# A change to a kernel

A Trainium2 kernel in Tile. Each change is traced through the code before it is run; then its result is given, and at the end why.

## The inputs

From the reference program:

~~~python
D_MODEL = 1024
BATCH = 1
SEQ = 512
DEPTH = 1
D_SC = 512
SC_KERNEL = 3
D_POOL = 512
POOL_WINDOWS = (2, 4, 8, 16)
N_POOL_GROUPS = 4
POOL_GROUP = D_POOL // N_POOL_GROUPS
POOL_OUT_GROUP = D_MODEL // N_POOL_GROUPS
D_CONF = 512
CONF_KERNEL = 31
N_DIFF_HEADS = 4
DIFF_HEAD_DIM = 64
D_DIFF_QK = N_DIFF_HEADS * 2 * DIFF_HEAD_DIM
D_DIFF_V = N_DIFF_HEADS * 2 * DIFF_HEAD_DIM
Q_BLOCK = 128
N_BRANCHES = 4
N_IN = 3 * D_SC + D_POOL + 2 * D_CONF + 2 * D_DIFF_QK + D_DIFF_V + N_BRANCHES * D_MODEL
D_FF = 2816
FFN_KERNEL = 3
EPS = 1e-6
kernel_name = "hybrid_parallel_gated_mixers"
_first_inputs = setup_inputs
_narrow_inputs = setup_inputs
~~~

The reference program's inputs, by name, type and shape:

~~~text
x: float32 [1, 512, 1024]
mix_norm: float32 [1, 1024]
w_in: float32 [1, 1024, 8704]
sc_conv: float32 [1, 3, 512]
sc_out: float32 [1, 512, 1024]
pool_w: float32 [1, 4, 128, 256]
pool_scale: float32 [1, 1024]
conf_conv: float32 [1, 31, 512]
conf_conv_b: float32 [1, 512]
conf_ln_g: float32 [1, 512]
conf_ln_b: float32 [1, 512]
conf_out: float32 [1, 512, 1024]
q_norm: float32 [1, 64]
k_norm: float32 [1, 64]
lambda_q1: float32 [1, 64]
lambda_k1: float32 [1, 64]
lambda_q2: float32 [1, 64]
lambda_k2: float32 [1, 64]
diff_subln: float32 [1, 128]
diff_out: float32 [1, 512, 1024]
w_o: float32 [1, 1024, 1024]
ffn_norm: float32 [1, 1024]
ffn_up: float32 [1, 1024, 5632]
ffn_conv: float32 [1, 3, 5632]
ffn_down: float32 [1, 2816, 1024]
~~~

## The kernel

This version passes the check below.

~~~python
import math
from contextlib import ExitStack
import concourse.bass as bass
import concourse.tile as tile
from concourse import mybir
from concourse._compat import with_exitstack
from concourse.masks import make_identity
F32 = mybir.dt.float32
F32R = mybir.dt.float32r
AF = mybir.ActivationFunctionType
ALU = mybir.AluOpType
AX = mybir.AxisListType
P = 128
T = 512
D = 1024
KD = D // P
HEADS = 4
HD = 64
DFF = 2816
NP = DFF // P
WINDOWS = (2, 4, 8, 16)
CK = 31
EPS = 1e-6
LAM_INIT = 0.8 - 0.6 * math.exp(0.0)
CW = 1024
TW = T + CK - 1
UPC = CW // P
AHEAD = 2
STEP = 14
TAP_UNITS = 330
LAG = 14
NEG = -1.0e30
COLS = {}
_n = 0
for _name, _w in (
    ("mix_norm", 8), ("ffn_norm", 8), ("sc_conv", 12), ("conf_conv", 4 * CK), ("conf_b", 4),
    ("ln_g", 4), ("ln_b", 4), ("pool_scale", 8), ("q_norm", 1), ("k_norm", 1), ("subln", 1),
    ("lam", 4 * HD), ("ffn_conv", 3 * 2 * NP),
):
    COLS[_name] = _n
    _n += _w
NCOLS = _n
@with_exitstack
def hybrid_layer_kernel(ctx: ExitStack, tc: tile.TileContext, xT: bass.AP, w: bass.AP, cols: bass.AP, out: bass.AP):
    nc = tc.nc
    const = ctx.enter_context(tc.tile_pool(name="const", bufs=1))
    big = ctx.enter_context(tc.tile_pool(name="big", bufs=1))
    wp = ctx.enter_context(tc.tile_pool(name="wp", bufs=3))
    mid = ctx.enter_context(tc.tile_pool(name="mid", bufs=44))
    tmp = ctx.enter_context(tc.tile_pool(name="tmp", bufs=10))
    sm = ctx.enter_context(tc.tile_pool(name="sm", bufs=2))
    psum = ctx.enter_context(tc.tile_pool(name="psum", bufs=8, space=bass.MemoryType.PSUM))
    def bank(name):
        return psum.tile([P, T], F32, tag="bank", name=name)
    def t2(name, dt=F32):
        return tmp.tile([P, TW], dt, tag="tmp", name=name)[:, :T]
    def m2(name, dt=F32R):
        return mid.tile([P, TW], dt, tag="mid", name=name)[:, :T]
    def padded(name, n, pool=tmp, tag="tmp"):
        t = pool.tile([P, TW], F32, tag=tag, name=name)
        nc.gpsimd.memset(t[:, :n], 0.0)
        return t
    chunks = []
    n_chunks = w.shape[0]
    def load_chunk(pieces=1):
        c = len(chunks)
        raw = wp.tile([P, CW], F32, tag="raw", name=f"wr{c}", bufs=2)
        nc.sync.dma_start(raw, w[c])
        hi = wp.tile([P, CW], F32R, tag="whi", name=f"wh{c}", bufs=3)
        lo = wp.tile([P, CW], F32R, tag="wlo", name=f"wl{c}", bufs=3)
        for i in range(pieces):
            s = slice(i * CW // pieces, (i + 1) * CW // pieces)
            nc.scalar.copy(hi[:, s], raw[:, s])
            nc.vector.tensor_tensor(out=lo[:, s], in0=raw[:, s], in1=hi[:, s].bitcast(F32), op=ALU.subtract)
        chunks.append((hi, lo))
    events = []
    state = {"unit": 0}
    def at(u, f):
        events.append((u, len(events), f))
        events.sort(key=lambda e: e[:2])
    def after(d, f):
        at(state["unit"] + d, f)
    def unit(width=1):
        u = state["unit"]
        state["unit"] += width
        while events and events[0][0] <= u:
            events.pop(0)[2]()
        c, o = divmod(u, UPC)
        while len(chunks) <= min(c + AHEAD, n_chunks - 1):
            load_chunk()
        s = slice(o * P, (o + width) * P)
        return chunks[c][0][:, s], chunks[c][1][:, s]
    def mm3(ps, a, b, start, stop):
        nc.tensor.matmul(ps, a[0], b[0], start=start, stop=False)
        nc.tensor.matmul(ps, a[0], b[1], start=False, stop=False)
        nc.tensor.matmul(ps, a[1], b[0], start=False, stop=stop)
    def project(ps, act):
        n = len(act)
        for k in range(n):
            mm3(ps, unit(), act[k], k == 0, k == n - 1)
    def project_pair(names, act):
        n = len(act)
        pss = [bank(x) for x in names]
        ws = [[] for _ in names]
        for i, ps in enumerate(pss):
            for k in range(n):
                ws[i].append(unit())
                if k < n - 1:
                    mm3(ps, ws[i][k], act[k], k == 0, False)
        for i, ps in enumerate(pss):
            mm3(ps, ws[i][n - 1], act[n - 1], n == 1, True)
        return pss
    def split(src, name, scale=None, dst=None):
        hi, lo = dst or (m2(name + "h"), m2(name + "l"))
        if scale is None:
            nc.scalar.copy(hi, src)
            nc.vector.tensor_tensor(out=lo, in0=src, in1=hi.bitcast(F32), op=ALU.subtract)
        else:
            nc.scalar.activation(hi, src, AF.Copy, scale=scale)
            nc.vector.scalar_tensor_tensor(
                out=lo, in0=src, scalar=scale, in1=hi.bitcast(F32), op0=ALU.mult, op1=ALU.subtract)
        return hi, lo
    def tsplit(src, name):
        return split(src, name, dst=(t2(name + "h", F32R), t2(name + "l", F32R)))
    colt = const.tile([P, NCOLS], F32, name="colt")
    def col(name, i=0, n=1):
        o = COLS[name] + i
        return colt[:, o:o + n]
    nc.sync.dma_start(colt[:, :16], cols[:, :16])
    xt = [m2(f"x{k}", F32) for k in range(KD)]
    raw = []
    def raw_in(k):
        nc.sync.dma_start(xt[k], xT[k])
        raw.append(split(xt[k], f"raw{k}", scale=col("mix_norm", k)))
    raw_in(0)
    load_chunk(2)
    raw_in(1)
    load_chunk(2)
    raw_in(2)
    raw_in(3)
    load_chunk(2)
    raw_in(4)
    raw_in(5)
    raw_in(6)
    raw_in(7)
    nc.sync.dma_start(colt[:, 16:], cols[:, 16:])
    ones32 = const.tile([P, P], F32, name="ones32")
    nc.gpsimd.memset(ones32, 1.0)
    ones = const.tile([P, P], F32R, name="ones")
    nc.gpsimd.tensor_copy(ones, ones32)
    epsc = const.tile([P, 1], F32, name="epsc")
    nc.gpsimd.memset(epsc, EPS)
    ident = const.tile([P, P], F32, name="ident")
    make_identity(nc, ident)
    mask = const.tile([P, T], F32, name="mask")
    nc.gpsimd.memset(mask, 0.0)
    nc.gpsimd.affine_select(
        out=mask[:, T - P:], in_=mask[:, T - P:], pattern=[[-1, P]], base=0, channel_multiplier=1,
        compare_op=ALU.is_ge, fill=NEG)
    inv = const.tile([P, 16], F32, name="inv")
    for i in range(15):
        nc.gpsimd.memset(inv[:, i:i + 1], 1.0 / (i + 1))
    half = const.tile([P, 32], F32, name="half")
    nc.gpsimd.memset(half, -0.5)
    od = [big.tile([P, HEADS, T], F32R, name=f"od{i}") for i in range(2)]
    hs = big.tile([P, KD, 2, T], F32R, name="hs")
    def rsqrt(ps, scale, dst, name):
        v = t2(name + "v")
        nc.scalar.activation(v, ps, AF.Identity, scale=scale, bias=epsc)
        s = t2(name + "s")
        nc.scalar.activation(s, v, AF.Sqrt)
        nc.vector.reciprocal(dst, s)
        nc.vector.tensor_tensor(out=s, in0=dst, in1=dst, op=ALU.mult)
        nc.vector.scalar_tensor_tensor(out=s, in0=s, scalar=-0.5, in1=v, op0=ALU.mult, op1=ALU.mult)
        nc.vector.scalar_tensor_tensor(out=dst, in0=s, scalar=1.5, in1=dst, op0=ALU.add, op1=ALU.mult)
        return dst
    def rsqrt_small(sums, scale, n, name):
        v = sm.tile([P, 32], F32, tag="rv", name=f"{name}v")
        nc.vector.tensor_scalar(out=v[:, :n], in0=sums, scalar1=scale, scalar2=EPS, op0=ALU.mult, op1=ALU.add)
        r = sm.tile([P, 32], F32, tag="rr", name=f"{name}r")
        nc.gpsimd.tensor_tensor(out=r[:, :n], in0=v[:, :n], in1=half[:, :n], op=ALU.pow)
        return r
    def colsum(total, name):
        a = tsplit(total, name)
        ps = bank(name)
        nc.tensor.matmul(ps, ones, a[0], start=True, stop=False)
        nc.tensor.matmul(ps, ones, a[1], start=False, stop=True)
        return ps
    def add_square(total, src, first, name):
        q = total if first else t2(name)
        nc.scalar.activation(q, src, AF.Square)
        if not first:
            nc.vector.tensor_tensor(out=total, in0=total, in1=q, op=ALU.add)
    rs = const.tile([P, T], F32, name="rs")
    total = const.tile([P, T], F32, name="total")
    glus = [padded(f"glu{j}", CK - 1, mid, "mid") for j in range(4)]
    def conf_glu(j, pa, pg):
        g = t2(f"g{j}")
        nc.vector.tensor_tensor(out=g, in0=pg, in1=rs, op=ALU.mult)
        nc.scalar.activation(g, g, AF.Sigmoid)
        nc.vector.tensor_tensor(out=g, in0=g, in1=rs, op=ALU.mult)
        nc.vector.tensor_tensor(out=glus[j][:, CK - 1:], in0=pa, in1=g, op=ALU.mult)
    first = [bank(f"ca{i}") for i in range(4)]
    for k in range(KD):
        for ps in first:
            mm3(ps, unit(), raw[k], k == 0, k == KD - 1)
    for k in range(KD):
        add_square(total, xt[k], k == 0, f"sq{k}")
    rsqrt(colsum(total, "ss1"), 1.0 / D, rs, "r1")
    conf_glu(0, *first[:2])
    conf_glu(1, *first[2:])
    h = []
    def norm(k):
        t = t2(f"hn{k}")
        nc.vector.scalar_tensor_tensor(
            out=t, in0=xt[k], scalar=col("mix_norm", k), in1=rs, op0=ALU.mult, op1=ALU.mult)
        h.append(split(t, f"h{k}", dst=(hs[:, k, 0, :], hs[:, k, 1, :])))
    for j in range(2, 4):
        pa, pg = bank(f"pa{j}"), bank(f"pg{j}")
        project(pa, raw)
        project(pg, raw)
        if j == 2:
            for k in range(KD):
                norm(k)
        conf_glu(j, pa, pg)
    acc31 = [None] * 4
    def tap(j, i):
        wc = col("conf_conv", j * CK + i)
        if i == 0:
            acc31[j] = m2(f"cacc{j}", F32)
            nc.vector.tensor_scalar(
                out=acc31[j], in0=glus[j][:, :T], scalar1=wc, scalar2=col("conf_b", j), op0=ALU.mult, op1=ALU.add)
        else:
            nc.vector.scalar_tensor_tensor(
                out=acc31[j], in0=glus[j][:, i:i + T], scalar=wc, in1=acc31[j], op0=ALU.mult, op1=ALU.add)
    def time_major(name):
        pss = [bank(f"{name}{t}") for t in range(4)]
        for k in range(KD):
            wk = unit(4)
            for t in range(4):
                a = (h[k][0][:, t * P:(t + 1) * P], h[k][1][:, t * P:(t + 1) * P])
                mm3(pss[t], a, wk, k == 0, k == KD - 1)
        return pss
    def grouped(a):
        return a.rearrange("p (g d) -> p g d", d=HD)
    def qk_norm(name, pss):
        sums = sm.tile([P, 4, 8], F32, tag="sums", name=f"{name}ss")
        for t in range(4):
            q = t2(f"{name}q{t}")
            nc.scalar.activation(q, pss[t], AF.Square)
            nc.vector.tensor_reduce(out=sums[:, t, :], in_=grouped(q), op=ALU.add, axis=AX.X)
        r = rsqrt_small(sums.rearrange("p t g -> p (t g)"), 1.0 / HD, 32, name)
        rows = []
        for t in range(4):
            n = m2(f"{name}n{t}", F32)
            nc.vector.tensor_tensor(
                out=grouped(n), in0=grouped(pss[t]),
                in1=r[:, t * 8:(t + 1) * 8].unsqueeze(2).broadcast_to([P, 8, HD]), op=ALU.mult)
            rows.append(n)
        return rows
    def qk_heads(name, rows, gain):
        heads = []
        for i in range(HEADS):
            pt = bank(f"{name}T{i}")
            for t in range(4):
                nc.tensor.transpose(pt[:, t * P:(t + 1) * P], rows[t][:, i * P:(i + 1) * P], ident)
            heads.append(split(pt, f"{name}h{i}", scale=gain))
        return heads
    qg = const.tile([P, 1], F32, name="qg")
    nc.vector.tensor_scalar(out=qg, in0=col("q_norm"), scalar1=HD ** -0.5, scalar2=None, op0=ALU.mult)
    og = const.tile([P, 1], F32, name="og")
    nc.vector.tensor_scalar(out=og, in0=col("subln"), scalar1=1.0 - LAM_INIT, scalar2=None, op0=ALU.mult)
    lamt = t2("lamt")[:, :2 * HD].rearrange("p (a d) -> p a d", d=HD)
    lv = col("lam", 0, 4 * HD).rearrange("p (a d) -> p a d", d=HD)
    for i in range(2):
        nc.vector.tensor_tensor(out=lamt[:, i, :], in0=lv[:, 2 * i, :], in1=lv[:, 2 * i + 1, :], op=ALU.mult)
    lam2 = sm.tile([P, 2], F32, tag="lam2", name="lam2")
    nc.vector.tensor_reduce(out=lam2, in_=lamt, op=ALU.add, axis=AX.X)
    lam = const.tile([P, 1], F32, name="lamc")
    qrows = qk_norm("q", time_major("q"))
    kps = time_major("k")
    qT = qk_heads("q", qrows, qg)
    krows = qk_norm("k", kps)
    vps = time_major("v")
    kT = []
    after(2, lambda: kT.extend(qk_heads("k", krows, col("k_norm"))))
    v = [split(vps[t], f"v{t}") for t in range(4)]
    nc.scalar.activation(lam2, lam2, AF.Exp)
    nc.vector.tensor_tensor(out=lam, in0=lam2[:, 0:1], in1=lam2[:, 1:2], op=ALU.subtract)
    nc.vector.tensor_scalar(out=lam, in0=lam, scalar1=LAM_INIT, scalar2=None, op0=ALU.add)
    po = [None] * 4
    def scores(i, hd):
        n = (i + 1) * P
        qs = slice(i * P, n)
        sc = [bank(f"sc{i}{hd}{m}") for m in range(2)]
        for a, b, s0, s1 in ((0, 0, True, False), (0, 1, False, False), (1, 0, False, True)):
            for m in range(2):
                r = slice(m * HD, (m + 1) * HD)
                nc.tensor.matmul(sc[m][:, :n], qT[hd][a][r, qs], kT[hd][b][r, :n], start=s0, stop=s1)
        st = sm.tile([P, 4], F32, tag="st", name=f"st{i}{hd}")
        ps = []
        for m in range(2):
            p = t2(f"p{i}{hd}{m}")
            nc.vector.tensor_tensor_reduce(
                out=p[:, :n], in0=sc[m][:, :n], in1=mask[:, T - n:], scale=-1.0, scalar=-NEG, op0=ALU.add, op1=ALU.min,
                accum_out=st[:, m:m + 1])
            nc.scalar.activation(
                p[:, :n], p[:, :n], AF.Exp, bias=st[:, m:m + 1], scale=-1.0, accum_out=st[:, 2 + m:3 + m])
            ps.append(p)
        nc.vector.reciprocal(st[:, 2:4], st[:, 2:4])
        nc.vector.tensor_tensor(out=st[:, 3:4], in0=st[:, 3:4], in1=lam, op=ALU.mult)
        nc.scalar.activation(ps[1][:, :n], ps[1][:, :n], AF.Copy, scale=st[:, 3:4])
        nc.vector.scalar_tensor_tensor(
            out=ps[0][:, :n], in0=ps[0][:, :n], scalar=st[:, 2:3], in1=ps[1][:, :n],
            op0=ALU.mult, op1=ALU.subtract)
        after(LAG, lambda: values(i, hd, ps[0]))
    def values(i, hd, a):
        n = (i + 1) * P
        pt = bank(f"aT{i}{hd}")
        for j in range(i + 1):
            js = slice(j * P, (j + 1) * P)
            nc.tensor.transpose(pt[:, js], a[:, js], ident)
        at_ = tuple(x[:, :n] for x in (t2(f"ah{i}{hd}", F32R), t2(f"al{i}{hd}", F32R)))
        split(pt[:, :n], "", dst=at_)
        after(4, lambda: weighted(i, hd, at_))
    def weighted(i, hd, at_):
        if hd == 0:
            po[i] = bank(f"o{i}")
        vs = slice(hd * P, (hd + 1) * P)
        for j in range(i + 1):
            js = slice(j * P, (j + 1) * P)
            mm3(po[i][:, vs], (at_[0][:, js], at_[1][:, js]), (v[j][0][:, vs], v[j][1][:, vs]), j == 0, j == i)
        if hd == HEADS - 1:
            q = t2(f"oq{i}")
            nc.scalar.activation(q, po[i], AF.Square)
            so = sm.tile([P, HEADS], F32, tag="so", name=f"so{i}")
            nc.vector.tensor_reduce(out=so, in_=q.rearrange("p (g d) -> p g d", d=P), op=ALU.add, axis=AX.X)
            r = rsqrt_small(so, 1.0 / P, HEADS, f"or{i}")
            nc.vector.tensor_tensor(
                out=q.rearrange("p (g d) -> p g d", d=P), in0=po[i].rearrange("p (g d) -> p g d", d=P),
                in1=r[:, :HEADS].unsqueeze(2).broadcast_to([P, HEADS, P]), op=ALU.mult)
            after(LAG, lambda: turn(i, q))
    def turn(i, o):
        pt = bank(f"oT{i}")
        for hd in range(HEADS):
            hs_ = slice(hd * P, (hd + 1) * P)
            nc.tensor.transpose(pt[:, hs_], o[:, hs_], ident)
        ts = slice(i * P, (i + 1) * P)
        split(pt.rearrange("p (g d) -> p g d", d=P), "", scale=og, dst=(od[0][:, :, ts], od[1][:, :, ts]))
    u0 = state["unit"] + 8
    for i in range(4):
        for hd in range(HEADS):
            at(u0 + STEP * (i * HEADS + hd), lambda i=i, hd=hd: scores(i, hd))
    taps = [(j, i) for j in range(4) for i in range(CK)]
    u1, u2 = state["unit"], state["unit"] + TAP_UNITS
    for n, (j, i) in enumerate(taps):
        at(u1 + (u2 - u1) * n // len(taps), lambda j=j, i=i: tap(j, i))
    ysc = []
    def sc_in(j):
        pc = bank(f"c{j}")
        project(pc, h)
        c = t2(f"cs{j}")
        nc.scalar.copy(c, pc)
        px = bank(f"x{j}")
        project(px, h)
        u = padded(f"u{j}", 2)
        nc.vector.tensor_tensor(out=u[:, 2:2 + T], in0=px, in1=c, op=ALU.mult)
        nc.scalar.activation(c, u[:, 2:2 + T], AF.Copy, scale=col("sc_conv", j * 3 + 2))
        for i in (1, 0):
            nc.vector.scalar_tensor_tensor(
                out=c, in0=u[:, i:i + T], scalar=col("sc_conv", j * 3 + i), in1=c, op0=ALU.mult, op1=ALU.add)
        pb = bank(f"b{j}")
        project(pb, h)
        nc.vector.tensor_tensor(out=c, in0=pb, in1=c, op=ALU.mult)
        ysc.append(split(c, f"ysc{j}"))
    ypool = []
    def pool_in(g):
        win = WINDOWS[g]
        pp = bank(f"pi{g}")
        project(pp, h)
        x = padded(f"px{g}", 16)
        nc.scalar.copy(x[:, 16:16 + T], pp)
        cur, w2 = x, 1
        while w2 < win:
            nxt = tmp.tile([P, TW], F32, tag="tmp", name=f"ps{g}_{w2}")
            lo = 2 * w2 - 1
            nc.gpsimd.tensor_tensor(
                out=nxt[:, lo:16 + T], in0=cur[:, lo:16 + T], in1=cur[:, lo - w2:16 + T - w2], op=ALU.add)
            cur, w2 = nxt, 2 * w2
        o = t2(f"po{g}")
        nc.vector.scalar_tensor_tensor(
            out=o, in0=cur[:, 16:16 + T], scalar=1.0 / win, in1=x[:, 16:16 + T], op0=ALU.mult, op1=ALU.subtract)
        n = win - 1
        e = sm.tile([P, 16], F32, tag="edge", name=f"pe{g}")
        nc.vector.tensor_tensor(out=e[:, :n], in0=cur[:, 16:16 + n], in1=inv[:, :n], op=ALU.mult)
        nc.vector.tensor_tensor(out=o[:, :n], in0=e[:, :n], in1=x[:, 16:16 + n], op=ALU.subtract)
        ypool.append(split(o, f"yp{g}"))
    for j in range(4):
        sc_in(j)
    for g in range(4):
        pool_in(g)
    acc = [None] * KD
    merged = []
    def gate(m, name, keep=False):
        pg = bank(f"gt{name}{m}")
        project(pg, h)
        g = m2(f"sg{name}{m}", F32) if keep else t2(f"sg{name}{m}")
        nc.scalar.activation(g, pg, AF.Sigmoid)
        return g
    def merge(m, py, g, scale=None, first=False, last=False):
        o = m2(f"acc{m}", F32) if first else g
        if scale is None:
            nc.vector.tensor_tensor(out=o, in0=py, in1=g, op=ALU.mult)
        else:
            nc.vector.scalar_tensor_tensor(out=o, in0=py, scalar=scale, in1=g, op0=ALU.mult, op1=ALU.mult)
        if first:
            acc[m] = o
        else:
            nc.vector.tensor_tensor(out=acc[m], in0=acc[m], in1=o, op=ALU.add)
        if last:
            merged.append(split(acc[m], f"mg{m}"))
    def mixed(m, name, act):
        py = bank(f"y{name}{m}")
        project(py, act)
        return py
    for m in range(KD):
        py = mixed(m, "s", ysc)
        merge(m, py, gate(m, "s"), first=True)
    for m in range(KD):
        py = mixed(m, "p", [ypool[m // 2]])
        merge(m, py, gate(m, "p"), scale=col("pool_scale", m))
    ydiff = [(od[0][:, i, :], od[1][:, i, :]) for i in range(HEADS)]
    for m in range(KD):
        py = mixed(m, "d", ydiff)
        merge(m, py, gate(m, "d"))
    yconf = []
    gates = []
    def norm_mean():
        t = t2("cm")
        nc.vector.tensor_tensor(out=t, in0=acc31[0], in1=acc31[1], op=ALU.add)
        for j in (2, 3):
            nc.vector.tensor_tensor(out=t, in0=t, in1=acc31[j], op=ALU.add)
        mu = colsum(t, "mu")
        for j in range(4):
            nc.vector.scalar_tensor_tensor(
                out=acc31[j], in0=mu, scalar=-1.0 / 512, in1=acc31[j], op0=ALU.mult, op1=ALU.add)
            add_square(total, acc31[j], j == 0, f"cv{j}")
    def norm_out():
        rl = rsqrt(colsum(total, "var"), 1.0 / 512, t2("rl"), "rl")
        for j in range(4):
            a = acc31[j]
            nc.vector.tensor_tensor(out=a, in0=a, in1=rl, op=ALU.mult)
            nc.scalar.activation(a, a, AF.Silu, scale=col("ln_g", j), bias=col("ln_b", j))
            yconf.append(split(a, f"yc{j}"))
    for m in range(KD):
        if m == 2:
            while events:
                events.pop(0)[2]()
            norm_mean()
        if m == 4:
            norm_out()
        gates.append(gate(m, "c", True))
    for m in range(KD):
        merge(m, mixed(m, "c", yconf), gates[m], last=True)
    x1 = []
    for m in range(KD):
        x1.append(m2(f"x1{m}", F32))
        nc.sync.dma_start(x1[m], xT[m])
    x2 = []
    def wo_out(m, ps):
        nc.vector.tensor_tensor(out=x1[m], in0=ps, in1=x1[m], op=ALU.add)
        x2.append(split(x1[m], f"x2{m}", scale=col("ffn_norm", m), dst=(hs[:, m, 0, :], hs[:, m, 1, :])))
        add_square(total, x1[m], m == 0, f"sr{m}")
    pss = project_pair(["wo0", "wo1"], merged)
    for m in range(2):
        wo_out(m, pss[m])
    for m in range(2, KD):
        ps = bank(f"wo{m}")
        project(ps, merged)
        wo_out(m, ps)
    acts = []
    def ffn_conv(ps, p, half):
        u = padded(f"f{p}{half}", 2)
        nc.vector.tensor_tensor(out=u[:, 2:2 + T], in0=ps, in1=rs, op=ALU.mult)
        c = t2(f"fc{p}{half}")
        o = (half * NP + p) * 3
        nc.scalar.activation(c, u[:, 2:2 + T], AF.Copy, scale=col("ffn_conv", o + 2))
        for i in (1, 0):
            nc.vector.scalar_tensor_tensor(
                out=c, in0=u[:, i:i + T], scalar=col("ffn_conv", o + i), in1=c, op0=ALU.mult, op1=ALU.add)
        return c
    for p in range(NP):
        if p == 0:
            pss = project_pair(["fg0", "fu0"], x2)
            rsqrt(colsum(total, "ss2"), 1.0 / D, rs, "r2")
        else:
            pss = [bank(f"fg{p}"), bank(f"fu{p}")]
            for ps in pss:
                project(ps, x2)
        g = ffn_conv(pss[0], p, 0)
        nc.scalar.activation(g, g, AF.Silu)
        u = ffn_conv(pss[1], p, 1)
        nc.vector.tensor_tensor(out=g, in0=g, in1=u, op=ALU.mult)
        dst = (od[0][:, p, :], od[1][:, p, :]) if p < HEADS else None
        acts.append(split(g, f"a{p}", dst=dst))
    for m in range(KD):
        ps = bank(f"dn{m}")
        project(ps, acts)
        o = t2(f"out{m}")
        nc.vector.tensor_tensor(out=o, in0=ps, in1=x1[m], op=ALU.add)
        nc.sync.dma_start(out[m], o)
def _layout(x, mix_norm, w_in, sc_conv, sc_out, pool_w, pool_scale, conf_conv, conf_conv_b, conf_ln_g, conf_ln_b,
            conf_out, q_norm, k_norm, lambda_q1, lambda_k1, lambda_q2, lambda_k2, diff_subln, diff_out, w_o,
            ffn_norm, ffn_up, ffn_conv, ffn_down):
    import numpy as np
    f = np.float32
    xT = np.ascontiguousarray(np.asarray(x, f)[0].T.reshape(KD, P, T))
    def blocks(a):
        a = np.asarray(a, f)
        return a.reshape(a.shape[0] // P, P, a.shape[1] // P, P)
    w_in = np.asarray(w_in, f)[0]
    win = blocks(w_in)
    so, co, do, wo = (blocks(np.asarray(a, f)[0]) for a in (sc_out, conf_out, diff_out, w_o))
    up, dn = blocks(np.asarray(ffn_up, f)[0]), blocks(np.asarray(ffn_down, f)[0])
    pw = np.asarray(pool_w, f)[0]
    parts = []
    def tile_of(b, m):
        parts.extend(b[k, :, m, :] for k in range(b.shape[0]))
    for k in range(KD):
        parts.extend(win[k, :, m, :] for m in (16, 20, 17, 21))
    for j in range(2, 4):
        tile_of(win, 16 + j)
        tile_of(win, 20 + j)
    for c0 in (3072, 3584, 4096):
        parts.extend(w_in[k * P:(k + 1) * P, c0:c0 + 512] for k in range(KD))
    for j in range(4):
        for base in (4, 8, 0):
            tile_of(win, base + j)
    for g in range(4):
        tile_of(win, 12 + g)
    for br, outs in ((0, so), (1, None), (3, do), (2, None)):
        for m in range(KD):
            if br == 2:
                tile_of(win, 36 + br * 8 + m)
                continue
            if outs is None:
                parts.append(pw[m // 2][:, (m % 2) * P:(m % 2 + 1) * P])
            else:
                tile_of(outs, m)
            tile_of(win, 36 + br * 8 + m)
    for m in range(KD):
        tile_of(co, m)
    for m in range(KD):
        tile_of(wo, m)
    for p in range(NP):
        tile_of(up, p)
        tile_of(up, NP + p)
    for m in range(KD):
        tile_of(dn, m)
    stream = np.concatenate(parts, axis=1)
    w = np.ascontiguousarray(stream.reshape(P, -1, CW).transpose(1, 0, 2))
    def chan(v):
        v = np.asarray(v, f)
        return v.reshape(-1, P).T
    def taps(c):
        c = np.asarray(c, f)[0]
        return c.reshape(c.shape[0], -1, P).transpose(2, 1, 0).reshape(P, -1)
    def twice(v):
        v = np.asarray(v, f)[0]
        return np.concatenate([v, v])[:, None]
    lam = np.concatenate([np.asarray(a, f)[0] for a in (lambda_q1, lambda_k1, lambda_q2, lambda_k2)])
    cols = np.concatenate([
        chan(mix_norm), chan(ffn_norm), taps(sc_conv), taps(conf_conv), chan(conf_conv_b), chan(conf_ln_g),
        chan(conf_ln_b), chan(pool_scale), twice(q_norm), twice(k_norm), chan(diff_subln),
        np.broadcast_to(lam, (P, lam.size)), taps(ffn_conv)], axis=1)
    return {"xT": xT, "w": w, "cols": np.ascontiguousarray(cols)}
def kernel(**inputs):
    import numpy as np
    import concourse.bacc as bacc
    from concourse.bass_utils import run_bass_kernel_spmd
    arrays = _layout(**inputs)
    nc = bacc.Bacc("TRN2", target_bir_lowering=False, num_devices=1)
    args = [
        nc.dram_tensor(n, a.shape, mybir.dt.from_np(a.dtype), kind="ExternalInput").ap() for n, a in arrays.items()]
    args.append(nc.dram_tensor("outT", (KD, P, T), F32, kind="ExternalOutput").ap())
    with tile.TileContext(nc) as tc:
        hybrid_layer_kernel(tc, *args)
    r = run_bass_kernel_spmd(nc, [arrays], core_ids=[0])
    o = np.asarray(r.results[0]["outT"])
    return np.ascontiguousarray(o.reshape(D, T).T)[None]
~~~

## The check

Each version is built for the chip and then run in the instruction-level simulator with its race detector on. The run must end, and the outputs must be finite and agree with the reference within bounds. A version can fail by a data race, a semaphore race, a deadlock, NaN or inf, wrong values, a read of memory that it has not written, or a refusal by the build. The simulator fills memory that was never written with NaN and refuses most reads of bytes that still belong to an earlier tile. Tile gives a tile its slot at its first write; tiles of one tag take their slots in the order in which the code first writes them, while other ready work may be reordered; a deadlock over slots is found when the kernel is built. The race detector takes semaphore waits and drains, with what follows from them, as order. Queue order serves between TensorE's matmuls and transposes, except in the row-tile case below; on another engine it does not order a compute instruction's write after an earlier compute instruction's read, whatever the distance. It also counts as data races, when nothing orders them, two engines on one PSUM bank and 32-partition quadrant, reads included; two matmuls from different row tiles of one tiling mode into one bank and quadrant; and two Pool instructions in which different Q7 cores both read or both write the same 16 partitions, the cores being counted from each operand's start partition. A wait on an engine's compute instruction covers its earlier compute instructions. Most reads of SBUF or PSUM bytes last written under another tensor's name are refused, padding included.

## Change 1, to the kernel above

~~~diff
--- before.py
+++ after.py
@@ -26,9 +26,20 @@
 TW = T + CK - 1
 UPC = CW // P
 AHEAD = 2
-STEP = 14
-TAP_UNITS = 330
-LAG = 14
+STEP = 13
+TAP0 = 32
+TAP1 = 500
+VLAG = 6
+OLAG = 8
+WARM = 8
+PLAG = 12
+NLAG = 6
+ALAG = 8
+HP = 50
+RLAG = 4
+QLAG = 20
+MANUAL = []
+LAG = 18
 NEG = -1.0e30
 COLS = {}
 _n = 0
@@ -40,15 +51,16 @@
     COLS[_name] = _n
     _n += _w
 NCOLS = _n
+NG = 16
 @with_exitstack
 def hybrid_layer_kernel(ctx: ExitStack, tc: tile.TileContext, xT: bass.AP, w: bass.AP, cols: bass.AP, out: bass.AP):
     nc = tc.nc
     const = ctx.enter_context(tc.tile_pool(name="const", bufs=1))
     big = ctx.enter_context(tc.tile_pool(name="big", bufs=1))
     wp = ctx.enter_context(tc.tile_pool(name="wp", bufs=3))
-    mid = ctx.enter_context(tc.tile_pool(name="mid", bufs=44))
+    mid = ctx.enter_context(tc.tile_pool(name="mid", bufs=36))
     tmp = ctx.enter_context(tc.tile_pool(name="tmp", bufs=10))
-    sm = ctx.enter_context(tc.tile_pool(name="sm", bufs=2))
+    sm = ctx.enter_context(tc.tile_pool(name="sm", bufs=4))
     psum = ctx.enter_context(tc.tile_pool(name="psum", bufs=8, space=bass.MemoryType.PSUM))
     def bank(name):
         return psum.tile([P, T], F32, tag="bank", name=name)
@@ -62,16 +74,23 @@
         return t
     chunks = []
     n_chunks = w.shape[0]
+    early = []
+    def fetch(c, pieces=1):
+        raw = wp.tile([P, CW], F32, tag="raw", name=f"wr{c}", bufs=2)
+        for i in range(pieces):
+            s = slice(i * CW // pieces, (i + 1) * CW // pieces)
+            nc.sync.dma_start(raw[:, s], w[c][:, s])
+        return raw
     def load_chunk(pieces=1):
         c = len(chunks)
-        raw = wp.tile([P, CW], F32, tag="raw", name=f"wr{c}", bufs=2)
-        nc.sync.dma_start(raw, w[c])
+        raw = early.pop(0) if early else fetch(c)
         hi = wp.tile([P, CW], F32R, tag="whi", name=f"wh{c}", bufs=3)
         lo = wp.tile([P, CW], F32R, tag="wlo", name=f"wl{c}", bufs=3)
-        for i in range(pieces):
-            s = slice(i * CW // pieces, (i + 1) * CW // pieces)
-            nc.scalar.copy(hi[:, s], raw[:, s])
-            nc.vector.tensor_tensor(out=lo[:, s], in0=raw[:, s], in1=hi[:, s].bitcast(F32), op=ALU.subtract)
+        with tc.high_priority(HP):
+            for i in range(pieces):
+                s = slice(i * CW // pieces, (i + 1) * CW // pieces)
+                nc.scalar.copy(hi[:, s], raw[:, s])
+                nc.vector.tensor_tensor(out=lo[:, s], in0=raw[:, s], in1=hi[:, s].bitcast(F32), op=ALU.subtract)
         chunks.append((hi, lo))
     events = []
     state = {"unit": 0}
@@ -122,32 +141,50 @@
         return hi, lo
     def tsplit(src, name):
         return split(src, name, dst=(t2(name + "h", F32R), t2(name + "l", F32R)))
-    colt = const.tile([P, NCOLS], F32, name="colt")
+    gains = const.tile([P, NG], F32, name="gains")
+    colt = const.tile([P, NCOLS - NG], F32, name="colt")
     def col(name, i=0, n=1):
         o = COLS[name] + i
-        return colt[:, o:o + n]
-    nc.sync.dma_start(colt[:, :16], cols[:, :16])
-    xt = [m2(f"x{k}", F32) for k in range(KD)]
-    raw = []
-    def raw_in(k):
-        nc.sync.dma_start(xt[k], xT[k])
-        raw.append(split(xt[k], f"raw{k}", scale=col("mix_norm", k)))
-    raw_in(0)
-    load_chunk(2)
-    raw_in(1)
-    load_chunk(2)
-    raw_in(2)
-    raw_in(3)
-    load_chunk(2)
-    raw_in(4)
-    raw_in(5)
-    raw_in(6)
-    raw_in(7)
-    nc.sync.dma_start(colt[:, 16:], cols[:, 16:])
+        return gains[:, o:o + n] if o < NG else colt[:, o - NG:o - NG + n]
     ones32 = const.tile([P, P], F32, name="ones32")
     nc.gpsimd.memset(ones32, 1.0)
     ones = const.tile([P, P], F32R, name="ones")
-    nc.gpsimd.tensor_copy(ones, ones32)
+    nc.scalar.copy(ones, ones32)
+    xin = [big.tile([P, 4, T], F32, tag=f"od{i}", name=f"xin{i}") for i in range(2)]
+    hs = big.tile([P, KD, 2, T], F32R, name="hs")
+    at_ = [big.tile([P, 4, T], F32R, name=f"at{i}") for i in range(2)]
+    xt = [xin[k // 4][:, k % 4, :] for k in range(KD)]
+    raw = []
+    total = const.tile([P, T], F32, name="total")
+    def raw_in(k):
+        raw.append(split(xt[k], f"raw{k}", scale=col("mix_norm", k)))
+    nc.sync.dma_start(gains, cols[:, :NG])
+    nc.sync.dma_start(xt[0], xT[0])
+    early.append(fetch(0, 2))
+    nc.sync.dma_start(xt[1], xT[1])
+    early.append(fetch(1))
+    nc.sync.dma_start(xin[0][:, 2:4, :], xT[2:4].rearrange("k p t -> p k t"))
+    nc.sync.dma_start(xin[1], xT[4:8].rearrange("k p t -> p k t"))
+    zeros = t2("zeros", F32R)
+    nc.vector.memset(zeros.bitcast(F32), 0.0)
+    warm = psum.tile([P, T], F32, tag="bank", name="warm")
+    for i in range(WARM):
+        nc.tensor.matmul(warm, zeros[:, :P], zeros, start=True, stop=True)
+    def add_square(total, src, first, name, eng=None):
+        q = total if first else t2(name)
+        nc.scalar.activation(q, src, AF.Square)
+        if not first:
+            (eng or nc.vector).tensor_tensor(out=total, in0=total, in1=q, op=ALU.add)
+    with tc.manual_schedule(engines={mybir.EngineType.Activation, mybir.EngineType.DVE}):
+        raw_in(0)
+        load_chunk(2)
+        raw_in(1)
+        load_chunk(2)
+        for k in range(2):
+            add_square(total, xt[k], k == 0, f"sq{k}", nc.gpsimd)
+    nc.sync.dma_start(colt, cols[:, NG:])
+    if MANUAL:
+        ctx.enter_context(tc.manual_schedule(engines={getattr(mybir.EngineType, e) for e in MANUAL}))
     epsc = const.tile([P, 1], F32, name="epsc")
     nc.gpsimd.memset(epsc, EPS)
     ident = const.tile([P, P], F32, name="ident")
@@ -162,14 +199,12 @@
         nc.gpsimd.memset(inv[:, i:i + 1], 1.0 / (i + 1))
     half = const.tile([P, 32], F32, name="half")
     nc.gpsimd.memset(half, -0.5)
-    od = [big.tile([P, HEADS, T], F32R, name=f"od{i}") for i in range(2)]
-    hs = big.tile([P, KD, 2, T], F32R, name="hs")
     def rsqrt(ps, scale, dst, name):
         v = t2(name + "v")
         nc.scalar.activation(v, ps, AF.Identity, scale=scale, bias=epsc)
         s = t2(name + "s")
-        nc.scalar.activation(s, v, AF.Sqrt)
-        nc.vector.reciprocal(dst, s)
+        nc.scalar.activation(s, v, AF.Ln)
+        nc.scalar.activation(dst, s, AF.Exp, scale=-0.5)
         nc.vector.tensor_tensor(out=s, in0=dst, in1=dst, op=ALU.mult)
         nc.vector.scalar_tensor_tensor(out=s, in0=s, scalar=-0.5, in1=v, op0=ALU.mult, op1=ALU.mult)
         nc.vector.scalar_tensor_tensor(out=dst, in0=s, scalar=1.5, in1=dst, op0=ALU.add, op1=ALU.mult)
@@ -186,13 +221,9 @@
         nc.tensor.matmul(ps, ones, a[0], start=True, stop=False)
         nc.tensor.matmul(ps, ones, a[1], start=False, stop=True)
         return ps
-    def add_square(total, src, first, name):
-        q = total if first else t2(name)
-        nc.scalar.activation(q, src, AF.Square)
-        if not first:
-            nc.vector.tensor_tensor(out=total, in0=total, in1=q, op=ALU.add)
     rs = const.tile([P, T], F32, name="rs")
-    total = const.tile([P, T], F32, name="total")
+    rsT = const.tile([P, 4], F32, name="rsT")
+    rs2T = const.tile([P, 4], F32, name="rs2T")
     glus = [padded(f"glu{j}", CK - 1, mid, "mid") for j in range(4)]
     def conf_glu(j, pa, pg):
         g = t2(f"g{j}")
@@ -201,14 +232,30 @@
         nc.vector.tensor_tensor(out=g, in0=g, in1=rs, op=ALU.mult)
         nc.vector.tensor_tensor(out=glus[j][:, CK - 1:], in0=pa, in1=g, op=ALU.mult)
     first = [bank(f"ca{i}") for i in range(4)]
+    def input_norm():
+        ps = bank("ss1")
+        for t in range(4):
+            nc.tensor.matmul(ps[:, t:t + 1], total[:, t * P:(t + 1) * P], ones32[:, :1], start=True, stop=True)
+        r = rsqrt_small(ps[:, :4], 1.0 / D, 4, "r1")
+        nc.vector.tensor_copy(rsT, r[:, :4])
+        nc.vector.scalar_tensor_tensor(
+            out=rs2T, in0=rsT, scalar=1.0 / HD, in1=rsT, op0=ALU.mult, op1=ALU.mult)
+        after(RLAG, spread_norm)
+    def spread_norm():
+        pb = bank("rsb")
+        for t in range(4):
+            nc.tensor.matmul(
+                pb[:, t * P:(t + 1) * P], rsT[:, t:t + 1].broadcast_to([P, P]), ident, start=True, stop=True)
+        nc.scalar.copy(rs, pb)
+        conf_glu(0, *first[:2])
+        conf_glu(1, *first[2:])
     for k in range(KD):
+        if k >= 2:
+            raw_in(k)
+            add_square(total, xt[k], k == 0, f"sq{k}", nc.gpsimd)
         for ps in first:
             mm3(ps, unit(), raw[k], k == 0, k == KD - 1)
-    for k in range(KD):
-        add_square(total, xt[k], k == 0, f"sq{k}")
-    rsqrt(colsum(total, "ss1"), 1.0 / D, rs, "r1")
-    conf_glu(0, *first[:2])
-    conf_glu(1, *first[2:])
+    input_norm()
     h = []
     def norm(k):
         t = t2(f"hn{k}")
@@ -219,10 +266,9 @@
         pa, pg = bank(f"pa{j}"), bank(f"pg{j}")
         project(pa, raw)
         project(pg, raw)
-        if j == 2:
-            for k in range(KD):
-                norm(k)
         conf_glu(j, pa, pg)
+    for k in range(KD):
+        after(NLAG * k, lambda k=k: norm(k))
     acc31 = [None] * 4
     def tap(j, i):
         wc = col("conf_conv", j * CK + i)
@@ -238,25 +284,30 @@
         for k in range(KD):
             wk = unit(4)
             for t in range(4):
-                a = (h[k][0][:, t * P:(t + 1) * P], h[k][1][:, t * P:(t + 1) * P])
+                a = (raw[k][0][:, t * P:(t + 1) * P], raw[k][1][:, t * P:(t + 1) * P])
                 mm3(pss[t], a, wk, k == 0, k == KD - 1)
         return pss
     def grouped(a):
         return a.rearrange("p (g d) -> p g d", d=HD)
     def qk_norm(name, pss):
-        sums = sm.tile([P, 4, 8], F32, tag="sums", name=f"{name}ss")
+        rows = []
         for t in range(4):
             q = t2(f"{name}q{t}")
             nc.scalar.activation(q, pss[t], AF.Square)
-            nc.vector.tensor_reduce(out=sums[:, t, :], in_=grouped(q), op=ALU.add, axis=AX.X)
-        r = rsqrt_small(sums.rearrange("p t g -> p (t g)"), 1.0 / HD, 32, name)
-        rows = []
+            sums = sm.tile([P, 8], F32, tag="sums", name=f"{name}ss{t}")
+            nc.vector.tensor_reduce(out=sums, in_=grouped(q), op=ALU.add, axis=AX.X)
+            nc.vector.tensor_scalar(
+                out=sums, in0=sums, scalar1=rs2T[:, t:t + 1], scalar2=EPS, op0=ALU.mult, op1=ALU.add)
+            nc.gpsimd.tensor_tensor(out=sums, in0=sums, in1=half[:, :8], op=ALU.pow)
+            rows.append(sums)
+        def apply(t):
+            n = m2(f"{name}n{t}", F32)
+            nc.vector.scalar_tensor_tensor(
+                out=grouped(n), in0=grouped(pss[t]), scalar=rsT[:, t:t + 1],
+                in1=rows[t].unsqueeze(2).broadcast_to([P, 8, HD]), op0=ALU.mult, op1=ALU.mult)
+            rows[t] = n
         for t in range(4):
-            n = m2(f"{name}n{t}", F32)
-            nc.vector.tensor_tensor(
-                out=grouped(n), in0=grouped(pss[t]),
-                in1=r[:, t * 8:(t + 1) * 8].unsqueeze(2).broadcast_to([P, 8, HD]), op=ALU.mult)
-            rows.append(n)
+            after(ALAG + 2 * t, lambda t=t: apply(t))
         return rows
     def qk_heads(name, rows, gain):
         heads = []
@@ -277,18 +328,21 @@
     lam2 = sm.tile([P, 2], F32, tag="lam2", name="lam2")
     nc.vector.tensor_reduce(out=lam2, in_=lamt, op=ALU.add, axis=AX.X)
     lam = const.tile([P, 1], F32, name="lamc")
+    taps = [(j, i) for j in range(4) for i in range(CK)]
+    u1, u2 = state["unit"] + TAP0, state["unit"] + TAP1
+    for n, (j, i) in enumerate(taps):
+        at(u1 + (u2 - u1) * n // len(taps), lambda j=j, i=i: tap(j, i))
     qrows = qk_norm("q", time_major("q"))
-    kps = time_major("k")
-    qT = qk_heads("q", qrows, qg)
-    krows = qk_norm("k", kps)
+    qT, kT = [], []
+    after(QLAG, lambda: qT.extend(qk_heads("q", qrows, qg)))
+    krows = qk_norm("k", time_major("k"))
+    after(QLAG, lambda: kT.extend(qk_heads("k", krows, col("k_norm"))))
     vps = time_major("v")
-    kT = []
-    after(2, lambda: kT.extend(qk_heads("k", krows, col("k_norm"))))
-    v = [split(vps[t], f"v{t}") for t in range(4)]
+    od = [big.tile([P, HEADS, T], F32R, tag=f"od{i}", name=f"od{i}") for i in range(2)]
+    v = [split(vps[t], f"v{t}", scale=rsT[:, t:t + 1]) for t in range(4)]
     nc.scalar.activation(lam2, lam2, AF.Exp)
     nc.vector.tensor_tensor(out=lam, in0=lam2[:, 0:1], in1=lam2[:, 1:2], op=ALU.subtract)
     nc.vector.tensor_scalar(out=lam, in0=lam, scalar1=LAM_INIT, scalar2=None, op0=ALU.add)
-    po = [None] * 4
     def scores(i, hd):
         n = (i + 1) * P
         qs = slice(i * P, n)
@@ -320,41 +374,30 @@
         for j in range(i + 1):
             js = slice(j * P, (j + 1) * P)
             nc.tensor.transpose(pt[:, js], a[:, js], ident)
-        at_ = tuple(x[:, :n] for x in (t2(f"ah{i}{hd}", F32R), t2(f"al{i}{hd}", F32R)))
-        split(pt[:, :n], "", dst=at_)
-        after(4, lambda: weighted(i, hd, at_))
-    def weighted(i, hd, at_):
-        if hd == 0:
-            po[i] = bank(f"o{i}")
+        split(pt[:, :n].rearrange("p (j q) -> p j q", q=P), "",
+              dst=tuple(x[:, :i + 1, i * P:n] for x in at_))
+        if i == 3:
+            after(VLAG, lambda: weighted(hd))
+    def weighted(hd):
+        po = bank(f"o{hd}")
         vs = slice(hd * P, (hd + 1) * P)
-        for j in range(i + 1):
-            js = slice(j * P, (j + 1) * P)
-            mm3(po[i][:, vs], (at_[0][:, js], at_[1][:, js]), (v[j][0][:, vs], v[j][1][:, vs]), j == 0, j == i)
-        if hd == HEADS - 1:
-            q = t2(f"oq{i}")
-            nc.scalar.activation(q, po[i], AF.Square)
-            so = sm.tile([P, HEADS], F32, tag="so", name=f"so{i}")
-            nc.vector.tensor_reduce(out=so, in_=q.rearrange("p (g d) -> p g d", d=P), op=ALU.add, axis=AX.X)
-            r = rsqrt_small(so, 1.0 / P, HEADS, f"or{i}")
-            nc.vector.tensor_tensor(
-                out=q.rearrange("p (g d) -> p g d", d=P), in0=po[i].rearrange("p (g d) -> p g d", d=P),
-                in1=r[:, :HEADS].unsqueeze(2).broadcast_to([P, HEADS, P]), op=ALU.mult)
-            after(LAG, lambda: turn(i, q))
-    def turn(i, o):
-        pt = bank(f"oT{i}")
-        for hd in range(HEADS):
-            hs_ = slice(hd * P, (hd + 1) * P)
-            nc.tensor.transpose(pt[:, hs_], o[:, hs_], ident)
-        ts = slice(i * P, (i + 1) * P)
-        split(pt.rearrange("p (g d) -> p g d", d=P), "", scale=og, dst=(od[0][:, :, ts], od[1][:, :, ts]))
+        for j in range(4):
+            q = slice(j * P, T)
+            mm3(po[:, q], (v[j][0][:, vs], v[j][1][:, vs]), (at_[0][:, j, q], at_[1][:, j, q]), j == 0, j == 3)
+        q = t2(f"oq{hd}")
+        nc.scalar.activation(q, po, AF.Square)
+        a = tsplit(q, f"oq{hd}")
+        after(OLAG, lambda: head_out(hd, po, a))
+    def head_out(hd, po, a):
+        ps = bank(f"os{hd}")
+        nc.tensor.matmul(ps, ones, a[0], start=True, stop=False)
+        nc.tensor.matmul(ps, ones, a[1], start=False, stop=True)
+        r = rsqrt(ps, 1.0 / P, t2(f"or{hd}"), f"or{hd}")
+        nc.vector.scalar_tensor_tensor(out=r, in0=po, scalar=og, in1=r, op0=ALU.mult, op1=ALU.mult)
+        split(r, "", dst=(od[0][:, hd, :], od[1][:, hd, :]))
     u0 = state["unit"] + 8
-    for i in range(4):
-        for hd in range(HEADS):
-            at(u0 + STEP * (i * HEADS + hd), lambda i=i, hd=hd: scores(i, hd))
-    taps = [(j, i) for j in range(4) for i in range(CK)]
-    u1, u2 = state["unit"], state["unit"] + TAP_UNITS
-    for n, (j, i) in enumerate(taps):
-        at(u1 + (u2 - u1) * n // len(taps), lambda j=j, i=i: tap(j, i))
+    for n in range(16):
+        at(u0 + STEP * n, lambda n=n: scores(n % 4, n // 4))
     ysc = []
     def sc_in(j):
         pc = bank(f"c{j}")
@@ -387,6 +430,8 @@
             nc.gpsimd.tensor_tensor(
                 out=nxt[:, lo:16 + T], in0=cur[:, lo:16 + T], in1=cur[:, lo - w2:16 + T - w2], op=ALU.add)
             cur, w2 = nxt, 2 * w2
+        after(PLAG, lambda: pool_out(g, win, x, cur))
+    def pool_out(g, win, x, cur):
         o = t2(f"po{g}")
         nc.vector.scalar_tensor_tensor(
             out=o, in0=cur[:, 16:16 + T], scalar=1.0 / win, in1=x[:, 16:16 + T], op0=ALU.mult, op1=ALU.subtract)
@@ -501,7 +546,8 @@
         nc.scalar.activation(g, g, AF.Silu)
         u = ffn_conv(pss[1], p, 1)
         nc.vector.tensor_tensor(out=g, in0=g, in1=u, op=ALU.mult)
-        dst = (od[0][:, p, :], od[1][:, p, :]) if p < HEADS else None
+        home = od if p < 4 else at_ if p < 8 else None
+        dst = home and (home[0][:, p % 4, :], home[1][:, p % 4, :])
         acts.append(split(g, f"a{p}", dst=dst))
     for m in range(KD):
         ps = bank(f"dn{m}")
~~~

### Trace

1. Hunks in order.
- Constants: `STEP`, `LAG` and new lags; `MANUAL = []`.
- Pools: `mid` 44 to 36, `sm` 2 to 4.
- `fetch`/`early` split the `raw` DMA from `load_chunk`; `tc.high_priority(HP)`.
- `cols` become `gains` plus `colt`; x moves to `xin` in `big` tags `od0/od1`; new `at_` (2 × 8 KiB); warm matmuls on `zeros`; a `manual_schedule` block.
- `rsqrt` uses Ln/Exp.
- `input_norm`/`spread_norm` build `rsT`, `rs2T`, `rs` through banks `ss1`, `rsb`.
- `norm` becomes events; q/k/v read `raw`.
- `qk_norm` scales with `rsT`; `apply` and both `qk_heads` are delayed.
- Attention is head-major, with transposed output in `od`.
- `pool_out` is delayed; FFN acts also live in `at_`.

2. Space. `big` gains 16384 bytes; `mid` loses 8 × 2176 = 17408. `rsT`, `rs2T` add 64; `gains`+`colt` is 64+2208 against 2272, equal. `sm` goes from 2×(128+128+128+32+32+32+64)=1088 to 4×(128+128+32+32+32+64)=1664, +576. Net −384 bytes, below a total that already fitted. Closed.

3. Columns. `mix_norm` is 0..7, `ffn_norm` 8..15, so `o < NG` picks `gains`; `sc_conv` starts at 16, so `colt` column 0 gets `cols[:, 16]`. Closed.

4. Chunks. `early` holds 0 and 1, and `raw` has two slots. `load_chunk(2)` pops each with c=0,1; chunk 2 comes from `unit()` with u=0. In the manual block ACT and DVE follow code order: raw0, chunk 0, raw1, chunk 1, squares; each needs only DMAs already issued. No cycle there.

5. Warm-up. `zeros` is written in its T columns through `bitcast(F32)` and read as F32R under the same tile; `warm` is never read. Zero bits suit both types. Whether a builder check objects to an F32R operand written as F32 is not in the printed lines; the Trainium skill does not say. This stays a small residual risk.

6. Input norm. `ps[:, t:t+1]` = total-slice transposed times a ones column: tokens on partitions, column t. Each has start=True in one bank; the Trainium skill's PSUM page says `first_mm` clears bits, not data, so earlier columns stay. `rsT[:, :4]` follows. `spread_norm`: out[m,n] = sum over k of rsT[k,t]·ident[k,n] = rsT[n,t], so `rs` is correct. `ident` is made before. The event is at unit 36, inside `project(pa)`; banks then are ca0–3, pa2, rsb and perhaps ss1, at most 7, with pg2 the eighth. Both first `conf_glu` calls come before `conf_glu(2)`. Closed.

7. `norm` events run at Q+0..Q+42, with Q the first unit of q. `project(pc, h)` starts at S=Q+96, so `h` is complete. They are the last reads of `xin`; `od` is first written in `head_out`, later in code. Closed.

8. q/k arithmetic. sum(q²)·rs²/HD+EPS to the power −0.5, then ps·rsT·r, equals the former result on normalised input. One PSUM input per Vector instruction. `sums` has 4 slots; q's are read by Q+32+16, k's are first written later at Q+64. Banks: q's 4 and k's 4 make 8; `apply` frees q's in the trips at 8, 12 and 16 units, and `qk_heads` asks at 20. Closed.

9. Head attention. `values(i)` writes `x[:, :i+1, i*P:n]`; `weighted` reads `at_[j, j*P:T]`, meaning columns i≥j: every one is written. With scores n at u, values come at u+19, weighted at u+26, the next head's first values at u+32. So the single `at_` buffer is read before rewrite in code order, and Tile adds the waits. j=0 starts all 512 columns; j=3 adds to the last 128. Output is [d, query], so `og` per partition is right. `ones` sums over d, with scale 1/P. Last `head_out` is near S+238, before `ydiff` at S+296. Closed.

10. `mid` with 36 slots, early. raw 16, glus 4, q rows 4, acc31 1, qT 8 = 33. At kT, V+20: v has consumed raw 0–4, so 6 raws remain: 6+4+8+4+1+8 = 31. At S: qT 8, kT 8, v 8, glus/acc31 5 = 29. ysc at S+24: 31; head 0 frees 4 at S+47; ysc ends at 33 by S+96; head 1 frees 4 at S+99; yp0–2 reach 35 by S+132.

11. `mid` over the limit? At S+140 `acc0` makes 36, and yp3 asks for 37 and 38. Is this a cycle? `scores` n=11 at S+151 frees head 2's four tiles and needs no `mid` tile: only two `tmp`, two banks and one `st`. Live `tmp` is o, p10 and two new. Between lie only matmuls of py1/pg1 and `values`, which write `at_`. The waiting split therefore blocks nothing that its release needs, since other ready work may pass it and `MANUAL` is empty.
With those four back, acc1 makes 35, acc2 36 and acc31[2] replaces glus1; acc3 at S+176 asks for 37, acc4 and acc5 follow. The release is `scores` n=15 at S+203. Held meanwhile: banks py3–py6, two `sc`, so 6, with a passing `pt`, `pg`, or po/os fitting 8; `tmp` g3–g5 and three p, 6 of 10. `head_out(2)` at S+186 needs only `tmp` and banks. Release comes, then ysc frees 8 at S+216. Delays, no cycle.

12. `mid` late. Gates, acc, acc31, yconf: 28. merged 16, yconf 8, x1 8: 32. FFN: x1 8 plus 14 pairs for p=8..21: 8+28 = 36, exactly the limit, all writable. `od` and `at_` have been fully read. Closed.

13. `tmp` with delayed pool: at pool 3 (S+128) x2, cur2, two `a` of head 1, p8, p9, then x3, cur, nxt: 9 of 10. `head_out` at S+134: x3, cur3, p9, two `a`, v, s, r: 8. `ypool` is appended in order at S+116, 124, 132, 140, before its use at S+224. Closed.

14. Taps run to Q+500 and the remainder is flushed at m == 2 before `norm_mean`. Ln then Exp with scale −0.5 gives v^−0.5, and the Newton step refines the table error that the Trainium skill's ScalarE page reports. Gpsimd adds on `total` are SBUF only. Closed.

15. Weighing. The riskiest access is the oversubscribed `mid` tag around acc3; it closes because `scores` takes only `tmp`, bank and `sm` tiles, so `scores` n=15 can run and free head 3's slots. The FFN tail fits exactly. What remains is a slot deadlock if the scheduler is less free than assumed, and a refusal of the `zeros` bitcast. The forecast is a pass.

Verdict before the run: it passes the check (chance of passing: 77 in 100).

### Result

The version passed the check.

## Why change 1 passed

A near version deadlocked:

~~~text
DeadlockException: Deadlock detected!
Tile a18h_5856 (needed by I-5858, InstTensorCopy from kernel.py::134) is waiting for a slot of tag 'mid' of pool 'mid' (bufs=36); all of that tag's slots are held by a10h_5200, a10l_5201, a11h_5282, a11l_5283, a12h_5364, a12l_5365, a13h_5446, a13l_5447, a14h_5528, a14l_5529, a15h_5610, a15l_5611, a16h_5692, a16l_5693, a17h_5774, a17l_5775, a4h_4708, a4l_4709, a5h_4790, a5l_4791, a6h_4872, a6l_4873, a7h_4954, a7l_4955, a8h_5036, a8l_5037, a9h_5118, a9l_5119, x10_3985, x11_3987, x12_3989, x13_3991, x14_3993, x15_3995, x16_3997, x17_3999.
[cut]
~~~

From that version to this one (the hunks that bear on the fault; 7 others are left out):

~~~diff
--- before.py
+++ after.py
@@ -543,5 +547,6 @@
         u = ffn_conv(pss[1], p, 1)
         nc.vector.tensor_tensor(out=g, in0=g, in1=u, op=ALU.mult)
-        dst = (od[0][:, p, :], od[1][:, p, :]) if p < HEADS else None
+        home = od if p < 4 else at_ if p < 8 else None
+        dst = home and (home[0][:, p % 4, :], home[1][:, p % 4, :])
         acts.append(split(g, f"a{p}", dst=dst))
     for m in range(KD):
~~~

The tightest place is the `mid` tag in the FFN, now `bufs=36`. Every activation pair lives until `project(ps, acts)`, which starts only after the whole `NP` = 22 loop. The eight `x1` tiles also live until the output add, so nothing held there can be freed earlier.

The deciding rule, a live set no larger than `bufs`, comes from the message and the code.

The near version homed only `p < HEADS` in `od`. Its message lists a4 to a17, 14 pairs or 28 tiles, plus eight x1 tiles: 36. `a18h` then asks for a slot that only the down-projection could release, and that needs a18 to a21 as well. Its full need was 18 pairs plus 8, or 44, exactly the `bufs=44` that protected the same line in the kernel before the change.

`home = od if p < 4 else at_ if p < 8 else None` moves pairs 4 to 7, eight tiles, into `at_`. That leaves p=8 to 21: 28 plus 8, exactly 36. `at_` is free by then, because its last readers are the matmuls of `weighted(3)`, issued long before, and Tile orders the reuse. The deadlock arose at build, so that version gave no program for a chip.

The trace in hindsight. The forecast was right. Step 12 decided it: "x1 8 plus 14 pairs for p=8..21: 8+28 = 36, exactly the limit", which matches the slot list of the near version's message once four pairs move.

Two slips: step 14 says "Taps run to Q+500 and the remainder is flushed at m == 2". The last tap is event 464 past Q+32, at Q+496, and m == 2 comes at Q+504, so no tap remains. Step 11's "Between lie only matmuls of py1/pg1 and `values`" leaves out the taps at S+143, S+147 and S+151 and a weight-chunk load at S+144; none of these asks for a new `mid` tile, so its conclusion stands.

Recounted and right: space (step 2), the banks and `sums` of step 8, and the slots and units of steps 9 to 13. The pass settles step 5's doubt about the `zeros` bitcast, and step 11's reliance on other work passing the waiting split.

To carry over. When a pool's `bufs` is cut, list every tile of the tag that stays live together until one late consumer, and check that enough of them have been given another, already dead, home; here 44 became 36 only with the four pairs placed in `at_`.
